# A change to a kernel

A Trainium2 kernel in raw Bass. Each change is traced through the code before it is run; then its result is given, and at the end why.

## The inputs

From the reference program:

~~~python
D_MODEL = 1024
BATCH = 1
SEQ = 256
DEPTH = 2
GRID_W = 64
HEAD_DIM = 64
ATTN_HEADS = 8
ATTN_KV_HEADS = 2
ATTN_WIDTH = ATTN_HEADS * HEAD_DIM
KV_WIDTH = ATTN_KV_HEADS * HEAD_DIM
HY_HEADS = 4
HY_WIDTH = HY_HEADS * HEAD_DIM
HY_ORDER = 2
FN_GROUPS = 4
FN_WIDTH = FN_GROUPS * HEAD_DIM
D_MIX = ATTN_WIDTH + HY_WIDTH + FN_WIDTH
HY_PROJ = (HY_ORDER + 1) * HY_WIDTH
IN_COLS = ATTN_WIDTH + 2 * KV_WIDTH + HY_PROJ + FN_WIDTH
Q_BLOCK = 128
ROPE_THETA = 10000.0
SHORT_CONV = 3
HY_BANDS = 8
HY_POS_FEATS = 1 + 2 * HY_BANDS
HY_FILTER_WIDTH = 64
HY_FILTERS = HY_ORDER * 2 * HY_WIDTH
HY_FAST_DECAY_PCT = 0.3
HY_SLOW_DECAY_PCT = 1.5
HY_DECAY_TARGET = 1e-2
PEER_KEYS = 128
PEER_EXPERTS = PEER_KEYS * PEER_KEYS
PEER_HEADS = 8
PEER_DK = 256
PEER_TOPK = 16
PEER_TOKEN_BLOCK = 128
EPS = 1e-6
kernel_name = 'hybrid_attn_hyena_fnet_peer_encoder'
_drawn_inputs = setup_inputs
def setup_inputs(seed: int = 0) -> dict:
    key = jax.random.key(seed)
    ks = jax.random.split(key, 32)
    def nrm(k, shape, scale):
        return jax.random.normal(k, shape, jnp.float32) * scale
    def gain(k, shape):
        return 1.0 + 0.02 * jax.random.normal(k, shape, jnp.float32)
    return {
        'x': nrm(ks[0], (BATCH, SEQ, D_MODEL), 1.0),
        'norm1_g': gain(ks[1], (DEPTH, D_MODEL)),
        'w_in': nrm(ks[2], (DEPTH, D_MODEL, IN_COLS), D_MODEL ** -0.5),
        'q_norm_g': gain(ks[3], (DEPTH, HEAD_DIM)),
        'k_norm_g': gain(ks[4], (DEPTH, HEAD_DIM)),
        'hy_conv_w': nrm(ks[5], (DEPTH, SHORT_CONV, HY_PROJ), SHORT_CONV ** -0.5),
        'hy_conv_b': nrm(ks[6], (DEPTH, HY_PROJ), 0.02),
        'hy_w1': nrm(ks[7], (DEPTH, HY_POS_FEATS, HY_FILTER_WIDTH), HY_POS_FEATS ** -0.5),
        'hy_b1': nrm(ks[8], (DEPTH, HY_FILTER_WIDTH), 0.02),
        'hy_freq1': gain(ks[9], (DEPTH, HY_FILTER_WIDTH)),
        'hy_w2': nrm(ks[10], (DEPTH, HY_FILTER_WIDTH, HY_FILTER_WIDTH), HY_FILTER_WIDTH ** -0.5),
        'hy_b2': nrm(ks[11], (DEPTH, HY_FILTER_WIDTH), 0.02),
        'hy_freq2': gain(ks[12], (DEPTH, HY_FILTER_WIDTH)),
        'hy_w3': nrm(ks[13], (DEPTH, HY_FILTER_WIDTH, HY_FILTERS), HY_FILTER_WIDTH ** -0.5),
        'hy_bias': nrm(ks[14], (DEPTH, HY_ORDER, HY_WIDTH), 0.1),
        'fn_w': nrm(ks[15], (DEPTH, FN_GROUPS, HEAD_DIM, HEAD_DIM), HEAD_DIM ** -0.5),
        'fn_b': nrm(ks[16], (DEPTH, FN_WIDTH), 0.02),
        'mix_norm_g': gain(ks[17], (DEPTH, D_MIX)),
        'w_out': nrm(ks[18], (DEPTH, D_MIX, D_MODEL), D_MIX ** -0.5),
        'norm2_g': gain(ks[19], (DEPTH, D_MODEL)),
        'peer_w_query': nrm(ks[20], (DEPTH, D_MODEL, PEER_HEADS * PEER_DK), D_MODEL ** -0.5),
        'peer_sub_keys': nrm(ks[21], (DEPTH, 2, PEER_HEADS, PEER_KEYS, PEER_DK // 2), (PEER_DK // 2) ** -0.5),
        'peer_u': nrm(ks[22], (DEPTH, PEER_EXPERTS, D_MODEL), D_MODEL ** -0.5),
        'peer_v': nrm(ks[23], (DEPTH, PEER_EXPERTS, D_MODEL), PEER_HEADS ** -0.5),
        'final_g': gain(ks[24], (D_MODEL,)),
    }
def setup_inputs(seed=0):
    import zlib
    import numpy as np
    out = dict(_drawn_inputs(seed))
    spreads = {}
    factors = {'hy_freq2': 2.676, 'final_g': 2.815}
    for name, (base, spread) in spreads.items():
        noise = np.random.default_rng([zlib.crc32(name.encode()), seed]).standard_normal(out[name].shape)
        drawn = base * np.exp(spread * noise) if base else spread * noise
        out[name] = __import__('jax').numpy.asarray(drawn.astype(out[name].dtype))
    for name, factor in factors.items():
        out[name] = (out[name] * factor).astype(out[name].dtype)
    return out
~~~

## The kernel

This version passes the check below. Parts that the changes do not touch are left out, as marked.

~~~python
from contextlib import ExitStack
import concourse.bass as bass
from concourse import mybir
ALU = mybir.AluOpType
ACT = mybir.ActivationFunctionType
AX = mybir.AxisListType
F32 = mybir.dt.float32
F32R = mybir.dt.float32r
U32 = mybir.dt.uint32
P = 128
DEPTH = 2
SEQ = 256
D = 1024
TB = SEQ // P
DT = D // P
HEAD = 64
HEADS, KV_HEADS = 8, 2
A_W, KV_W, HY_W, FN_W = 512, 128, 256, 256
QKV = A_W + 2 * KV_W
# ... lines 20 to 24 left out
EPS = 1e-6
# ... lines 26 to 34 left out
KC = {"ident": 0, "iota": 128, "ones": 256, "cos": 384, "sin": 512, "neg_half": 640, "not_first": 641, "iota16": 642}
# ... lines 36 to 44 left out
PROBS_T, MIXED_SQ = 9984, 0
Y_SPEC, PROD = 8960, 19712
SPEC = 14592
ROPE_TAB = 17152
XN = 19712
PROBS = (6912, 7936, ROPE_TAB, ROPE_TAB + 1024)
P_QKV, P_T, FN_U = 21760, 23296, 24844
CONV, Z_T, ROPE, QN = 25356, 26892, 27404, 28684
Q_T, K_T, FN_P = 29964, 30988, 31500
# ... lines 54 to 57 left out
B0, A0, O0, Q0, U0, V0, TILES = 0, 8, 16, 24, 40, 168, 296
OUT_ORDER = (6, 7, 0, 1, 2, 3, 4, 5)
EARLY = 40
GATE0, GROUPS = 48, 64
GATE1 = GATE0 + GROUPS
LO_POOL = 2 * (O0 + 8) + 2 * EARLY + 2 * GROUPS
# ... lines 64 to 70 stand in the diff
class Signal:
    def __init__(self, sem, per_layer):
        self.sem, self.per_layer = sem, per_layer
def at(signal, layer, count):
    return signal.sem, layer * signal.per_layer + count
def hybrid_encoder(nc, x_in, w_proj, sub_keys, tab_u, tab_v, pvec, pmat, gain_qk, kconst, cfilter,
                   cdft, final_g, out):
    with ExitStack() as ctx:
        def sb(name, shape, dt=F32):
            return ctx.enter_context(nc.sbuf_tensor(name, shape, dt))
        def sig(name, per_layer):
            return Signal(ctx.enter_context(nc.semaphore(name)), per_layer)
# ... lines 83 to 95 left out
        small = sb("small", [P, 192])
        dist_abs = sb("dist_abs", [P, 4, P])
        sums = sb("sums", [P, 2, 2, SEQ])
        ps = ctx.enter_context(nc.psum_tensor("ps", [P, 8, 512], F32))
# ... lines 100 to 106 left out
        ident = kc[:, KC["ident"]:KC["ident"] + P]
# ... lines 108 to 111 left out
        neg_half = kc[:, KC["neg_half"]:KC["neg_half"] + 1]
        iota16 = kc[:, KC["iota16"]:KC["iota16"] + TOPK]
        def par(name, i=0, rows=P):
            return pv[0:rows, PV[name] + i:PV[name] + i + 1]
        ss = small[:, 0:2]
        rinv = small[:, 2:4]
        ss20 = small[:, 4:24]
        r20 = small[:, 24:44]
        mx, nmx, rs, rrs = (small[:, c:c + 16] for c in range(128, 192, 16))
# ... lines 121 to 124 left out
        ms20 = small[:, 106:126]
# ... lines 126 to 141 left out
        def mat(name):
            return dft[:, CD[name]:CD[name] + 512].rearrange("p (b f) -> p b f", b=TB)
        xn = area(XN, 2048).rearrange("p (b d) -> p b d", b=TB)
        p_qkv = area(P_QKV, TB * QKV).rearrange("p (b n) -> p b n", b=TB)
        p_t = area(P_T, 6 * 258).rearrange("p (k t) -> p k t", k=6)
        fn_u = area(FN_U, 512).rearrange("p (k t) -> p k t", k=2)
# ... lines 148 to 153 left out
        rope = area(ROPE, 1280)
        rot = onef[:, 0:1280]
        gqk = area(GAIN_QK, 640)
        cos_g = area(ROPE_TAB, 1280).rearrange("p (b n) -> p b n", b=TB)
        sin_g = area(ROPE_TAB + 1280, 1280).rearrange("p (b n) -> p b n", b=TB)
        k_twice = picksf[:, 0:512].rearrange("p (b g e d) -> p b g e d", b=TB, g=2, e=2)
        q_t = area(Q_T, 1024).rearrange("p (k t) -> p k t", k=4)
        k_t = area(K_T, 512).rearrange("p (k t) -> p k t", k=2)
        probs = [area(start, 1024).rearrange("p (s k) -> p s k", s=4) for start in PROBS]
        probs_t = area(PROBS_T, 4096).rearrange("p (u b s q) -> p u b s q", u=4, b=TB, s=4)
        fn_p = area(FN_P, 1024).rearrange("p (b q m c) -> p b q m c", b=TB, q=2, m=2)
# ... lines 165 to 194 left out
        half_used = sig("half_used", 2 * TILES)
# ... lines 196 to 208 left out
        rope_tab_done = sig("rope_tab_done", 1)
# ... lines 210 to 218 left out
        chan_done = sig("chan_done", 4)
        qkv_done = sig("qkv_done", TB)
        qk_sq = sig("qk_sq", 4)
# ... lines 222 to 226 left out
        y_ready = sig("y_ready", 2)
        hyena_done = sig("hyena_done", 2)
        fn1_ready = sig("fn1_ready", 2)
# ... lines 230 to 238 stand in the diff
        att_ready = sig("att_ready", 4)
        max_done = sig("max_done", 4)
        exp_done = sig("exp_done", 4)
        probs_done = sig("probs_done", 4)
        pT_ready = sig("pT_ready", 4)
        pT_act = sig("pT_act", 4)
        pT_dve = sig("pT_dve", 4)
        attn_ready = sig("attn_ready", 4)
        attn_sq = sig("attn_sq", TB)
        mix_hi = sig("mix_hi", 4)
        mix_lo = sig("mix_lo", 4)
# ... lines 250 to 418 left out
        def _(pe):
            mm, tr = nc.tensor.matmul, nc.tensor.transpose
            pe.wait_ge(const_in.sem, 16)
            for l in range(DEPTH):
# ... lines 423 to 470 left out
                def channels(k):
                    for h in range(2):
                        in_halves(A0 + k, h)
                        for c in range(4 * h, 4 * h + 4):
                            bank = ps[:, c // 2, (c % 2) * 256:(c % 2) * 256 + 256]
                            col = slice((c % 4) * P, (c % 4 + 1) * P)
                            hi, lo = half(tab_hi, A0 + k, h)[:, col], half(tab_lo, A0 + k, h)[:, col]
                            mm(bank, hi, x_lo[:, k, :], start=(k == 0 and c % 2 == 0), stop=False,
                               skip_group_check=True)
                            mm(bank, hi, x_hi[:, k, :], start=False, stop=False, skip_group_check=True)
                            last = mm(bank, lo, x_hi[:, k, :], start=False, stop=(k == DT - 1), skip_group_check=True)
                        last.then_inc(half_used.sem, 1)
# ... lines 483 to 524 left out
                else:
# ... lines 526 to 537 left out
                    for k in range(DT):
                        qkv(k)
# ... lines 540 to 562 stand in the diff
                    else:
                        pe.wait_ge(*at(hyena_done, l, 1))
                    for b in range(TB):
                        for c in range(2):
                            last = tr(ps[:, 0, b * 256 + c * P:b * 256 + (c + 1) * P],
                                      conv[:, c, b * P:(b + 1) * P], ident)
                    last.then_inc(zT_ready.sem, 1)
# ... lines 570 to 575 stand in the diff
                                last = mm(ps[:, 1 + n, f * 256:(f + 1) * 256], mat(name)[:, b, f * P:(f + 1) * P],
                                          z_t[:, b, :], start=(b == 0), stop=(b == 1))
                    last.then_inc(u_spec_ready.sem, 1)
                def hyena_inverse(o):
                    pe.wait_ge(*at(y_spec_done, l, o + 1))
                    for c in range(2):
                        for n, name in enumerate(("icos", "isin")):
                            for f in range(2):
                                last = mm(ps[:, 0, c * 256:(c + 1) * 256], y_spec[:, n, f, c * P:(c + 1) * P],
# ... lines 585 to 591 stand in the diff
                                      fn_m[:, :, q, :], start=True, stop=True)
# ... lines 593 to 640 stand in the diff
                            last = mm(ps[:, bank, b:b + 1], mixed_sq[:, c, b * P:(b + 1) * P], ones[:, 0:1],
                                      start=(c == c0), stop=(c == c1 - 1))
                    last.then_inc(group_ready.sem, 1)
                def output_tile(n, banks, before=None):
                    c, first, final = OUT_ORDER[n], n in (0, 2), n in (1, 5)
                    for h, b in ((h, b) for h in range(2) for b in range(TB)):
# ... lines 647 to 656 left out
                        if b == 1:
                            last.then_inc(half_used.sem, 1)
                def output_last():
                    for b in range(TB):
                        tok = slice(b * P, (b + 1) * P)
                        for n in (6, 7):
                            c = OUT_ORDER[n]
                            for h in range(2):
                                if b == 0:
                                    in_halves(O0 + n, h)
                                if n == 6 and HYENA_BANKS[b][h] == HYENA_SUMS:
# ... lines 668 to 670 left out
                                mm(bank, x_hi[:, c, tok], lo, start=(n == 6), stop=False, skip_group_check=True)
                                mm(bank, x_hi[:, c, tok], hi, start=False, stop=False, skip_group_check=True)
                                last = mm(bank, x_lo[:, c, tok], hi, start=False, stop=(n == 7), skip_group_check=True)
                                if b == 1:
# ... lines 675 to 708 stand in the diff
                pe.wait_ge(*at(out_added, l, 4))
                pe.wait_ge(*at(hyena_sq, l, 1))
                group_sums(4, 6, HYENA_SUMS)
                pe.wait_ge(*at(mix_lo, l, 4))
# ... lines 713 to 716 left out
                for n in range(16):
                    part, k = n // 8, n % 8
                    pe.wait_ge(*at(h_hi, l, DT + k + 1))
                    pe.wait_ge(*at(h_lo, l, DT + (DT if part else k + 1)))
                    for h in range(2):
# ... lines 722 to 731 left out
                        last.then_inc(half_used.sem, 1)
# ... lines 733 to 860 left out
        def _(act):
            fn = nc.scalar.activation
            act.wait_ge(table_kept.sem, 1)
            fn(small[:, 125:126], small[:, 124:125], ACT.Square)
            for l in range(DEPTH):
                def upper(n, h, width=512):
                    if n >= 2:
                        act.wait_ge(*at(half_used, l, 2 * n - 2 if n in (A0, A0 + 1) else 2 * n + h - 3))
                    if h == 0:
                        act.wait_ge(*at(raw_in[n % 4], l, 16 * (n // 4 + 1)))
                    fn(half(tab_hi, n, h, width), half(raw, n, h, width), ACT.Copy).then_inc(hi_done.sem, 1)
                def square_sums():
                    for b in range(TB):
                        act.wait_ge(*at(layer_done, l, b + 1))
                        fn(x_lo[:, b * 4:(b + 1) * 4, :], x[:, b, :].rearrange("p (k t) -> p k t", k=4), ACT.Square,
                           accum_out=ss[:, b:b + 1]).then_inc(sq_sum.sem, 1)
                def transposed_upper(gain, ready, first):
                    for k in range(DT):
                        if k % 2 == 0:
                            act.wait_ge(*at(xT_ready, l, ready + k // 2 + 1))
                        fn(x_hi[:, k, :], ps[:, first + k // 2, (k % 2) * 256:(k % 2) * 256 + 256], ACT.Copy,
                           scale=par(gain, k)).then_inc(h_hi.sem, 1)
# ... lines 883 to 889 left out
                def sine(m, n):
                    act.wait_ge(*at(sine_arg, m, n + 1))
                    fn((f_h1, f_h2)[n], arg, ACT.Sin).then_inc(sine_done.sem, 1)
                def filter_squares(m, b):
                    act.wait_ge(*at(filt_done, m, b + 1))
                    fn(filt_sq[:, b, :, :, :], filt[:, b, :, :, :], ACT.Square).then_inc(filt_sq_done.sem, 1)
                def filter_root(m, bank):
                    act.wait_ge(*at(f_norm_ready, m, 1))
                    fn(f_rn, ps[:, bank, :], ACT.Sqrt, bias=EPS).then_inc(f_root_done.sem, 1)
# ... lines 899 to 907 left out
                            filter_root(l, 2)
                for n in (8, 9):
                    upper(n, 0)
                    upper(n, 1)
                act.wait_ge(*at(half_used, l, 2 * (B0 + DT)))
# ... lines 913 to 955 stand in the diff
                       ACT.Copy).then_inc(pT_act.sem, 1)
                def attention_out(b):
                    act.wait_ge(*at(attn_ready, l, 2 * b + 2))
                    fn(mixed_sq[:, 0:4, b * P:(b + 1) * P], ps[:, 3, :].rearrange("p (k q) -> p k q", k=4),
                       ACT.Square).then_inc(attn_sq.sem, 1)
                    for k in range(4):
                        last = fn(x_hi[:, k, b * P:(b + 1) * P], ps[:, 3, k * P:(k + 1) * P], ACT.Copy,
                                  scale=par("gm", k))
                    last.then_inc(mix_hi.sem, 1)
# ... lines 965 to 996 stand in the diff
                act.wait_ge(*at(hyena_done, l, 2))
                fn(mixed_sq[:, 4:6, :], conv[:, 0:2, :], ACT.Square).then_inc(hyena_sq.sem, 1)
                for q in range(2):
                    last = fn(x_hi[:, 4 + q, :], conv[:, q, :], ACT.Copy, scale=par("gm", 4 + q))
# ... lines 1001 to 1006 left out
                act.wait_ge(*at(half_used, l, 2 * Q0))
                for b in range(TB):
                    act.wait_ge(*at(out_added, l, 8 + 2 * b + 2))
                    fn(x_lo[:, b * 4:(b + 1) * 4, :], x[:, b, :].rearrange("p (k t) -> p k t", k=4), ACT.Square,
                       accum_out=ss[:, b:b + 1]).then_inc(sq_sum.sem, 1)
# ... lines 1012 to 1017 left out
                for g in range(4):
                    fn(query_t[:, 2 * g:2 * g + 2, :], ps[:, g, :].rearrange("p (k t) -> p k t", k=2),
                       ACT.Copy).then_inc(query_act.sem, 1)
# ... lines 1021 to 1138 left out
            for n in range(2 * TB):
                act.wait_ge(last_added.sem, n + 1)
                fn(x_lo[:, 2 * n:2 * n + 2, :], x[:, n // 2, (n % 2) * 512:(n % 2 + 1) * 512]
                   .rearrange("p (k t) -> p k t", k=2), ACT.Square, scale=D ** -0.5,
                   accum_out=ss20[:, n:n + 1]).then_inc(last_sq.sem, 1)
        @block.gpsimd
        def _(pool):
            tt = nc.gpsimd.tensor_tensor
            pool.wait_ge(const_in.sem, 16)
            for l in range(DEPTH):
# ... lines 1149 to 1151 left out
                def lower(n, h, width=512):
                    if n >= 2:
                        pool.wait_ge(*at(half_used, l, 2 * n - 2 if n in (A0, A0 + 1) else 2 * n + h - 3))
# ... lines 1155 to 1169 left out
                for n in range(B0, B0 + DT):
                    if l == 0 and n >= B0 + 2:
                        if n == B0 + 2:
                            pool.wait_ge(*at(gqk_in, l, 16))
                        last = rope_tables(l, (n - B0 - 2) // 3, (n - B0 - 2) % 3)
                        if n == B0 + 7:
                            last.then_inc(rope_tab_done.sem, 1)
                    lower(n, 0, 384)
                    lower(n, 1, 384)
# ... lines 1179 to 1184 stand in the diff
                inverse_root(2, r6[:, 4:6], ms6[:, 4:6], 2)
                for n in range(O0 + 2, Q0):
                    if n == O0 + 4:
# ... lines 1188 to 1193 left out
                def u_lower(i):
                    for s in range(4):
                        for h in range(2):
                            pool.wait_ge(*at(half_used, l, i * 8 + 2 * (U0 + s) + h - 3))
# ... lines 1198 to 1208 left out
                set_ones(CAND, P * SEQ).then_inc(unit_set.sem, 1)
                nc.gpsimd.memset(area(GATE0 * SEQ, UNIT_A - GATE0 * SEQ), 1.0).then_inc(unit_set.sem, 1)
# ... lines 1211 to 1224 left out
        def _(dve):
# ... lines 1226 to 1232 left out
            for l in range(DEPTH):
                def link(ins):
                    count[0] += 1
                    ins.then_inc(dve_step.sem, 1)
                    dve.wait_ge(dve_step.sem, count[0])
# ... lines 1238 to 1311 left out
                else:
# ... lines 1313 to 1317 left out
                    filter_spectrum(4, 4)
                    transposed_lower("g1", 0, 0, 2, DT)
                v.memset(p_t[:, :, 0:1], 0.0)
# ... lines 1321 to 1327 stand in the diff
                    for tap in (1, 2):
                        for c in range(c0, c0 + 2):
                            last = v.scalar_tensor_tensor(conv[:, c, :], p_t[:, c, tap:tap + 256], par("cw", 6 * tap + c),
                                                          conv[:, c, :], ALU.mult, ALU.add)
                        if tap == 1:
                            link(last)
                    last.then_inc(conv_done.sem, 1)
                def hyena_multiply(o):
                    dve.wait_ge(*at(u_spec_ready, l, o + 1))
                    re = ps[:, 1, :].rearrange("p (k c) -> p k c", k=2)
                    im = ps[:, 2, :].rearrange("p (k c) -> p k c", k=2)
                    v.tensor_tensor(prod[:, 0, :, :], re, spec[:, 0:2, o, :], ALU.mult)
                    v.tensor_tensor(prod[:, 1, :, :], im, spec[:, 2:4, o, :], ALU.mult)
                    v.tensor_tensor(prod[:, 2, :, :], re, spec[:, 2:4, o, :], ALU.mult)
                    v.tensor_tensor(prod[:, 3, 0, :], im[:, 0, :], spec[:, 4, o, :], ALU.mult)
                    link(v.tensor_tensor(prod[:, 3, 1, :], im[:, 1, :], spec[:, 1, o, :], ALU.mult))
                    v.tensor_tensor(y_spec[:, 0, :, :], prod[:, 0, :, :], prod[:, 1, :, :], ALU.subtract)
                    v.tensor_tensor(y_spec[:, 1, :, :], prod[:, 2, :, :], prod[:, 3, :, :], ALU.add)\
                        .then_inc(y_spec_done.sem, 1)
                def hyena_gate(o):
# ... lines 1348 to 1353 left out
                    link(last)
                    v.tensor_tensor(conv[:, 0:2, :], prod[:, 0, :, :], conv[:, 2 + 2 * o:4 + 2 * o, :], ALU.mult)\
                        .then_inc(hyena_done.sem, 1)
                def softmax_max(u):
                    g = u % 2
                    dve.wait_ge(*at(att_ready, l, u + 1))
                    link(v.tensor_reduce(mx[:, 4 * u:4 * u + 4],
# ... lines 1361 to 1367 stand in the diff
                    dve.wait_ge(*at(exp_done, l, u + 1))
                    link(v.reciprocal(rrs[:, 4 * u:4 * u + 4], rs[:, 4 * u:4 * u + 4]))
                    v.tensor_tensor(probs[u], probs[u],
                                    rrs[:, 4 * u:4 * u + 4].rearrange("p (s a) -> p s a", a=1)
                                    .broadcast_to([P, 4, 256]), ALU.mult).then_inc(probs_done.sem, 1)
                def probs_transposed(u):
                    dve.wait_ge(*at(pT_ready, l, u + 1))
                    v.tensor_copy(probs_t[:, u, 1, :, :],
                                  ps[:, UNIT_BANKS[u] + 1, :].rearrange("p (s q) -> p s q", q=P))\
                        .then_inc(pT_dve.sem, 1)
                def mixed_lower(n, parts):
                    dve.wait_ge(*at(mix_hi, l, n))
                    for k, tok, src in parts:
                        last = v.scalar_tensor_tensor(x_lo[:, k, tok], src, par("gm", k),
                                                      x_hi[:, k, tok].bitcast(F32), ALU.mult, ALU.subtract)
                    last.then_inc(mix_lo.sem, 1)
                def attention_lower(n, b):
                    mixed_lower(n, [(k, slice(b * P, (b + 1) * P), ps[:, 3, k * P:(k + 1) * P]) for k in range(4)])
                def lower(n, h):
                    dve.wait_ge(*at(half_used, l, 2 * n + h - 3))
# ... lines 1388 to 1390 left out
                def group_mean(n, g, width, bank):
                    dve.wait_ge(*at(group_ready, l, n))
                    v.tensor_scalar(ms6[:, 2 * g:2 * g + 2], ps[:, bank, 0:2], 1.0 / width, EPS, ALU.mult,
                                    ALU.add).then_inc(mean_sq.sem, 1)
                def add_group(n, g, banks):
                    dve.wait_ge(*(at(out_first, l, 1) if n == 2 else at(half_used, l, 2 * (O0 + (2, 6)[n]))))
# ... lines 1397 to 1399 left out
                    for b in range(TB):
                        for h in range(2):
                            if n == 2 and b == 1:
                                dve.wait_ge(*at(half_used, l, 2 * Q0 - 1 + h))
                            v.scalar_tensor_tensor(x[:, b, h * 512:(h + 1) * 512], ps[:, banks[b][h], :],
# ... lines 1405 to 1473 stand in the diff
                lower(Q0, 0)
                lower(Q0, 1)
                add_group(2, 1, HYENA_BANKS)
                def block_mean(b):
                    dve.wait_ge(*at(sq_sum, l, 3 + b))
                    v.tensor_scalar(ms[:, b:b + 1], ss[:, b:b + 1], 1.0 / D, EPS, ALU.mult, ALU.add).then_inc(mean_sq.sem, 1)
# ... lines 1480 to 1493 left out
                dve.wait_ge(*at(half_used, l, 2 * U0))
# ... lines 1495 to 1518 left out
                for b in range(TB):
                    side = v_top[:, b, :, :].rearrange("p (h s) n -> p h s n", s=2)
# ... lines 1521 to 1740 left out
    sin = np.stack([-np.sin(ang), np.sin(ang)], axis=2).reshape(TB, P, 64)
# ... lines 1742 to 1828 left out
~~~

## The check

Each version is built for the chip and then run in the instruction-level simulator with its race detector on. The run must end, and the outputs must be finite and agree with the reference within bounds. A version can fail by a data race, a semaphore race, a deadlock, NaN or inf, wrong values, a read of memory that it has not written, or a refusal by the build. The simulator fills memory that was never written with NaN and refuses most reads of bytes that still belong to an earlier tile.

## Change 1, to the kernel above

~~~diff
--- before.py
+++ after.py
@@ -64,7 +64,7 @@
 LO_DVE = 2 * TILES - LO_POOL
 UNIT_BANKS = (4, 6, 4, 6)
 FNET_BANKS, ATTN_BANKS, HYENA_BANKS = ((4, 5), (6, 7)), ((1, 2), (3, 0)), ((4, 5), (6, 7))
-FNET_SUMS, ATTN_SUMS, HYENA_SUMS = 7, 2, 7
+FNET_SUMS, ATTN_SUMS, HYENA_SUMS = 7, 3, 7
 PARAM_MATS, PARAM_PIECES, DFT_PIECES = 2, 5, 6
 FOLLOWING = 1 + PARAM_PIECES + DFT_PIECES + 1
 FILTER0, FILTER1 = 16, 24
@@ -230,9 +230,9 @@
         fn1_done = sig("fn1_done", 2)
         fn2_ready = sig("fn2_ready", 1)
         fn2_done = sig("fn2_done", 1)
-        qk_mean = sig("qk_mean", TB)
+        qk_mean = sig("qk_mean", TB + 1)
         qk_root = sig("qk_root", 1)
-        rope_done = sig("rope_done", 1)
+        rope_done = sig("rope_done", 2)
         k_twice_done = sig("k_twice_done", 1)
         qkT_ready = sig("qkT_ready", 3)
         qkT_done = sig("qkT_done", 3)
@@ -540,23 +540,24 @@
                 pe.wait_ge(*at(spec_done, l, 5))
                 pe.wait_ge(*at(fn_m_done, l, 1))
                 pe.wait_ge(*at(h_lo, l, DT))
-                for k in range(DT - 1):
-                    channels(k)
-                pe.wait_ge(*at(qkv_done, l, TB))
-                pe.wait_ge(*at(rope_done, l, 1))
-                rope4 = rope.rearrange("p (b h d) -> p b h d", b=TB, h=10)
-                for g in range(3):
-                    if g == 2:
-                        pe.wait_ge(*at(k_twice_done, l, 1))
+                def keys_transposed():
+                    pe.wait_ge(*at(qkv_done, l, TB))
+                    pe.wait_ge(*at(k_twice_done, l, 1))
                     for k in range(2):
                         for b in range(TB):
-                            if g < 2:
-                                src = rope4[:, b, 4 * g + 2 * k:4 * g + 2 * k + 2, :].rearrange("p h d -> p (h d)")
-                            else:
-                                src = k_twice[:, b, k, :, :].rearrange("p e d -> p (e d)")
-                            last = tr(ps[:, 4 + g, k * 256 + b * P:k * 256 + (b + 1) * P], src, ident)
+                            last = tr(ps[:, 7, k * 256 + b * P:k * 256 + (b + 1) * P],
+                                      k_twice[:, b, k, :, :].rearrange("p e d -> p (e d)"), ident)
                     last.then_inc(qkT_ready.sem, 1)
-                channels(DT - 1)
+                def queries_transposed():
+                    pe.wait_ge(*at(rope_done, l, 2))
+                    rope4 = rope.rearrange("p (b h d) -> p b h d", b=TB, h=10)
+                    for g in range(2):
+                        for k in range(2):
+                            for b in range(TB):
+                                last = tr(ps[:, 4 + g, k * 256 + b * P:k * 256 + (b + 1) * P],
+                                          rope4[:, b, 4 * g + 2 * k:4 * g + 2 * k + 2, :].rearrange("p h d -> p (h d)"),
+                                          ident)
+                        last.then_inc(qkT_ready.sem, 1)
                 def hyena_transposes(o):
                     if o == 0:
                         pe.wait_ge(*at(conv_done, l, 1))
@@ -570,6 +571,7 @@
                 def hyena_forward(o):
                     pe.wait_ge(*at(zT_done, l, o + 1))
                     pe.wait_ge(*(at(y_spec_done, l, 1) if o else at(fn1_done, l, 2)))
+                    pe.wait_ge(*at(chan_done, l, 4))
                     for n, name in enumerate(("cos", "sin")):
                         for f in range(2):
                             for b in range(TB):
@@ -585,7 +587,7 @@
                                           mat(name)[:, f, :], start=(n + f == 0), stop=(n + f == 2))
                     last.then_inc(y_ready.sem, 1)
                 def fnet_channels():
-                    pe.wait_ge(*at(chan_done, l, 4))
+                    pe.wait_ge(*at(chan_done, l, 2))
                     for b in range(TB):
                         for q in range(2):
                             last = mm(ps[:, 3 - b, q * 256:(q + 1) * 256], fn_u[:, q, b * P:(b + 1) * P],
@@ -593,48 +595,54 @@
                         last.then_inc(fn1_ready.sem, 1)
                 def fnet_positions():
                     pe.wait_ge(*at(fn1_done, l, 2))
-                    pe.wait_ge(*at(mix_lo, l, 1))
-                    pe.wait_ge(*at(attn_sq, l, 1))
+                    pe.wait_ge(*at(pT_act, l, 3))
+                    pe.wait_ge(*at(pT_dve, l, 3))
                     for q in range(2):
                         for b in range(TB):
                             for n, name in enumerate(("fc", "fs")):
-                                last = mm(ps[:, 3, q * 256:(q + 1) * 256], fn_p[:, b, q, n, :], mat(name)[:, b, :],
+                                last = mm(ps[:, 4, q * 256:(q + 1) * 256], fn_p[:, b, q, n, :], mat(name)[:, b, :],
                                           start=(b + n == 0), stop=(b + n == 2))
                     last.then_inc(fn2_ready.sem, 1)
-                def attention_scores(u):
-                    if u == 0:
-                        pe.wait_ge(*at(qkT_done, l, 3))
+                def attention_scores(b):
+                    pe.wait_ge(*at(qkT_done, l, 3))
+                    if b:
+                        pe.wait_ge(*at(exp_done, l, 2))
+                    for s in range(4):
+                        for side in range(2):
+                            base = 64 * side
+                            last = mm(ps[:, UNIT_BANKS[2 * b + side] + s // 2, (s % 2) * 256:(s % 2) * 256 + 256],
+                                      q_t[base:base + 64, s, b * P:(b + 1) * P], k_t[base:base + 64, s // 2, :],
+                                      start=True, stop=True)
+                            if s == 3:
+                                last.then_inc(att_ready.sem, 1)
+                def attention_transposes(u):
+                    pe.wait_ge(*at(probs_done, l, u + 1))
+                    pe.wait_ge(*at(exp_done, l, u % 2 + 3))
                     if u >= 2:
                         pe.wait_ge(*at(pT_act, l, u - 1))
                         pe.wait_ge(*at(pT_dve, l, u - 1))
-                    b, base = u // 2, 64 * (u % 2)
-                    for s in range(4):
-                        last = mm(ps[:, UNIT_BANKS[u] + s // 2, (s % 2) * 256:(s % 2) * 256 + 256],
-                                  q_t[base:base + 64, s, b * P:(b + 1) * P], k_t[base:base + 64, s // 2, :],
-                                  start=True, stop=True)
-                    last.then_inc(att_ready.sem, 1)
-                def attention_transposes(u):
-                    pe.wait_ge(*at(probs_done, l, u + 1))
                     for kb in range(TB):
                         for s in range(4):
                             last = tr(ps[:, UNIT_BANKS[u] + kb, s * P:(s + 1) * P],
                                       probs[u][:, s, kb * P:(kb + 1) * P], ident)
                     last.then_inc(pT_ready.sem, 1)
-                def attention_values(u):
-                    pe.wait_ge(*at(pT_act, l, u + 1))
-                    pe.wait_ge(*at(pT_dve, l, u + 1))
-                    b, base = u // 2, 64 * (u % 2)
-                    if u == 0:
-                        pe.wait_ge(*at(fn1_done, l, 2))
-                    if u == 2:
-                        pe.wait_ge(*at(fn2_done, l, 1))
+                def attention_values(b):
+                    pe.wait_ge(*at(pT_act, l, 2 * b + 2))
+                    pe.wait_ge(*at(pT_dve, l, 2 * b + 2))
+                    if b:
+                        pe.wait_ge(*at(attn_sq, l, 1))
+                        pe.wait_ge(*at(mix_lo, l, 1))
+                    else:
+                        pe.wait_ge(*at(fn1_done, l, 1))
                     for s in range(4):
                         v_col = A_W + KV_W + (s // 2) * HEAD
                         for kb in range(TB):
-                            last = mm(ps[base:base + 64, 3, s * P:(s + 1) * P],
-                                      p_qkv[:, kb, v_col:v_col + HEAD], probs_t[:, u, kb, s, :],
-                                      start=(kb == 0), stop=(kb == 1))
-                    last.then_inc(attn_ready.sem, 1)
+                            for side in range(2):
+                                last = mm(ps[64 * side:64 * side + 64, 3, s * P:(s + 1) * P],
+                                          p_qkv[:, kb, v_col:v_col + HEAD], probs_t[:, 2 * b + side, kb, s, :],
+                                          start=(kb == 0), stop=(kb == 1))
+                                if s == 3 and kb == 1:
+                                    last.then_inc(attn_ready.sem, 1)
                 def group_sums(c0, c1, bank):
                     for b in range(TB):
                         for c in range(c0, c1):
@@ -675,34 +683,41 @@
                                     last.then_inc(half_used.sem, 1)
                         if b == 0:
                             last.then_inc(out_first.sem, 1)
+                for k in range(3):
+                    channels(k)
+                keys_transposed()
+                queries_transposed()
+                channels(3)
                 attention_scores(0)
+                channels(4)
+                channels(5)
                 attention_scores(1)
-                fnet_channels()
-                hyena_transposes(0)
-                hyena_forward(0)
+                channels(6)
+                channels(7)
                 attention_transposes(0)
                 attention_transposes(1)
+                fnet_channels()
                 attention_values(0)
-                attention_scores(2)
-                attention_values(1)
-                attention_scores(3)
-                hyena_inverse(0)
-                fnet_positions()
-                hyena_transposes(1)
+                hyena_transposes(0)
                 attention_transposes(2)
                 attention_transposes(3)
-                hyena_forward(1)
-                attention_values(2)
-                attention_values(3)
+                hyena_forward(0)
+                fnet_positions()
+                hyena_inverse(0)
+                pe.wait_ge(*at(pT_act, l, 4))
+                pe.wait_ge(*at(pT_dve, l, 4))
                 pe.wait_ge(*at(fnet_sq, l, 1))
                 group_sums(6, 8, FNET_SUMS)
                 pe.wait_ge(*at(mix_lo, l, 2))
                 output_tile(0, FNET_BANKS, {FNET_SUMS: ((mean_sq, 2),)})
-                hyena_inverse(1)
+                hyena_transposes(1)
+                attention_values(1)
+                hyena_forward(1)
                 output_tile(1, FNET_BANKS)
                 pe.wait_ge(*at(attn_sq, l, 2))
+                pe.wait_ge(*at(mix_lo, l, 3))
                 group_sums(0, 4, ATTN_SUMS)
-                pe.wait_ge(*at(mix_lo, l, 3))
+                hyena_inverse(1)
                 output_tile(2, ATTN_BANKS, {ATTN_SUMS: ((mean_sq, 3),), 0: ((hyena_done, 2),)})
                 for n in range(3, 6):
                     output_tile(n, ATTN_BANKS)
@@ -913,43 +928,53 @@
                 for n, cols in enumerate((384, 256, 384, 256)):
                     start = (n // 2) * 640 + (n % 2) * 384
                     fn(rope[:, start:start + cols], ps[:, 4 + n, 0:cols], ACT.Square).then_inc(qk_sq.sem, 1)
-                upper(10, 0)
-                upper(10, 1)
-                act.wait_ge(*at(qk_mean, l, 2))
-                fn(r20, ss20, ACT.Sqrt, scale=1.0 / HEAD, bias=EPS).then_inc(qk_root.sem, 1)
-                for n in (11, 12, 13):
+                fn(small[:, 45:46], neg_half, ACT.Exp)
+                for n in (10, 11):
                     upper(n, 0)
                     upper(n, 1)
                 act.wait_ge(*at(rope_done, l, 1))
+                act.wait_ge(*at(qk_root, l, 1))
                 for b in range(TB):
-                    last = fn(k_twice[:, b, :, :, :],
-                              rope[:, b * 640 + 512:(b + 1) * 640].rearrange("p (g a d) -> p g a d", g=2, a=1)
-                              .broadcast_to([P, 2, 2, HEAD]), ACT.Copy)
+                    for g in range(KV_HEADS):
+                        start = b * 640 + A_W + g * HEAD
+                        last = fn(k_twice[:, b, g, :, :], rope[:, start:start + HEAD].rearrange("p (a d) -> p a d", a=1)
+                                  .broadcast_to([P, 2, HEAD]), ACT.Copy,
+                                  scale=r20[:, 10 * b + HEADS + g:10 * b + HEADS + g + 1])
                 last.then_inc(k_twice_done.sem, 1)
+                upper(12, 0)
+                upper(12, 1)
+                for g, dst in ((3, k_t), (0, q_t[:, 0:2, :]), (1, q_t[:, 2:4, :])):
+                    act.wait_ge(*at(qkT_ready, l, (2, 3, 0, 1)[g]))
+                    fn(dst, ps[:, 4 + g, :].rearrange("p (k t) -> p k t", k=2), ACT.Copy,
+                       scale=1.0 if g == 3 else float(HEAD) ** 0.5).then_inc(qkT_done.sem, 1)
+                upper(13, 0)
+                upper(13, 1)
+                def exponentials(u):
+                    act.wait_ge(*at(max_done, l, u + 1))
+                    for s in range(4):
+                        head = 10 * (u // 2) + 2 * s + u % 2
+                        last = fn(probs[u][:, s, :],
+                                  ps[:, UNIT_BANKS[u] + s // 2, (s % 2) * 256:(s % 2) * 256 + 256], ACT.Exp,
+                                  bias=nmx[:, 4 * u + s:4 * u + s + 1], scale=r20[:, head:head + 1],
+                                  accum_out=rs[:, 4 * u + s:4 * u + s + 1])
+                    last.then_inc(exp_done.sem, 1)
+                exponentials(0)
+                exponentials(1)
                 for n in (14, 15):
                     upper(n, 0)
                     upper(n, 1)
-                for g in range(3):
-                    dst = (q_t[:, 0:2, :], q_t[:, 2:4, :], k_t)[g]
-                    act.wait_ge(*at(qkT_ready, l, g + 1))
-                    fn(dst, ps[:, 4 + g, :].rearrange("p (k t) -> p k t", k=2), ACT.Copy).then_inc(qkT_done.sem, 1)
+                exponentials(2)
+                exponentials(3)
                 act.wait_ge(*at(half_used, l, 2 * (A0 + DT)))
-                for g in range(3):
-                    fn(p_t[:, 2 * g:2 * g + 2, 1:257], ps[:, g, :].rearrange("p (k t) -> p k t", k=2),
-                       ACT.Copy).then_inc(chan_done.sem, 1)
-                fn(fn_u, ps[:, 3, :].rearrange("p (k t) -> p k t", k=2), ACT.Copy).then_inc(chan_done.sem, 1)
+                def channels_taken(g):
+                    if g == 3:
+                        fn(fn_u, ps[:, 3, :].rearrange("p (k t) -> p k t", k=2), ACT.Copy).then_inc(chan_done.sem, 1)
+                    else:
+                        fn(p_t[:, 2 * g:2 * g + 2, 1:257], ps[:, g, :].rearrange("p (k t) -> p k t", k=2),
+                           ACT.Copy).then_inc(chan_done.sem, 1)
                 def z_transposed(o):
                     act.wait_ge(*at(zT_ready, l, o + 1))
                     fn(z_t, ps[:, 0, :].rearrange("p (b c) -> p b c", b=TB), ACT.Copy).then_inc(zT_done.sem, 1)
-                def exponentials(u):
-                    act.wait_ge(*at(max_done, l, u + 1))
-                    g = u % 2
-                    for s in range(4):
-                        last = fn(probs[u][:, s, :],
-                                  ps[:, UNIT_BANKS[u] + s // 2, (s % 2) * 256:(s % 2) * 256 + 256], ACT.Exp,
-                                  bias=nmx[:, 4 * u + s:4 * u + s + 1], scale=HEAD ** -0.5,
-                                  accum_out=rs[:, 4 * u + s:4 * u + s + 1])
-                    last.then_inc(exp_done.sem, 1)
                 def probs_transposed(u):
                     act.wait_ge(*at(pT_ready, l, u + 1))
                     fn(probs_t[:, u, 0, :, :], ps[:, UNIT_BANKS[u], :].rearrange("p (s q) -> p s q", q=P),
@@ -965,32 +990,32 @@
                 def output_upper(n):
                     upper(O0 + n, 0)
                     upper(O0 + n, 1)
-                exponentials(0)
+                channels_taken(3)
+                channels_taken(2)
+                channels_taken(0)
+                probs_transposed(0)
+                probs_transposed(1)
+                channels_taken(1)
                 for b in range(TB):
                     act.wait_ge(*at(fn1_ready, l, b + 1))
                     fn(fn_p[:, b, :, :, :], ps[:, 3 - b, :].rearrange("p (q m c) -> p q m c", q=2, m=2),
                        ACT.Copy).then_inc(fn1_done.sem, 1)
                 z_transposed(0)
-                exponentials(1)
+                probs_transposed(2)
+                attention_out(0)
+                probs_transposed(3)
                 output_upper(0)
-                probs_transposed(0)
-                probs_transposed(1)
-                attention_out(0)
                 output_upper(1)
-                exponentials(2)
-                exponentials(3)
                 act.wait_ge(*at(fn2_ready, l, 1))
                 for q in range(2):
-                    last = fn(fn_u[:, q, :], ps[:, 3, q * 256:(q + 1) * 256], ACT.Identity, bias=par("fb", q))
+                    last = fn(fn_u[:, q, :], ps[:, 4, q * 256:(q + 1) * 256], ACT.Identity, bias=par("fb", q))
                 last.then_inc(fn2_done.sem, 1)
-                z_transposed(1)
                 act.wait_ge(*at(fn2_done, l, 1))
                 for q in range(2):
                     last = fn(x_hi[:, 6 + q, :], fn_u[:, q, :], ACT.Copy, scale=par("gm", 6 + q))
                 last.then_inc(mix_hi.sem, 1)
                 fn(mixed_sq[:, 6:8, :], fn_u, ACT.Square).then_inc(fnet_sq.sem, 1)
-                probs_transposed(2)
-                probs_transposed(3)
+                z_transposed(1)
                 attention_out(1)
                 output_upper(2)
                 output_upper(3)
@@ -1179,6 +1204,9 @@
                 for n in range(A0, A0 + DT):
                     lower(n, 0)
                     lower(n, 1)
+                    if n == A0 + 1:
+                        pool.wait_ge(*at(qk_mean, l, TB + 1))
+                        tt(r20, ms20, neg_half.broadcast_to([P, 20]), ALU.pow).then_inc(qk_root.sem, 1)
                 for n in range(O0, O0 + 2):
                     lower(n, 0)
                     lower(n, 1)
@@ -1321,7 +1349,7 @@
                 link(v.memset(p_t[:, :, 257:258], 0.0))
                 def convolve(pair):
                     c0 = 2 * pair
-                    dve.wait_ge(*at(chan_done, l, pair + 1))
+                    dve.wait_ge(*at(chan_done, l, (3, 4, 2)[pair]))
                     for c in range(c0, c0 + 2):
                         last = v.tensor_scalar(conv[:, c, :], p_t[:, c, 0:256], par("cw", c), par("cb", c), ALU.mult, ALU.add)
                     link(last)
@@ -1361,7 +1389,9 @@
                                          ps[:, UNIT_BANKS[u]:UNIT_BANKS[u] + 2, :]
                                          .rearrange("p k (s n) -> p (k s) n", n=256),
                                          AX.X, ALU.max))
-                    v.tensor_scalar(nmx[:, 4 * u:4 * u + 4], mx[:, 4 * u:4 * u + 4], -HEAD ** -0.5, None, ALU.mult)\
+                    first = 10 * (u // 2) + u % 2
+                    v.scalar_tensor_tensor(nmx[:, 4 * u:4 * u + 4], mx[:, 4 * u:4 * u + 4], -1.0,
+                                           r20[:, first:first + 7:2], ALU.mult, ALU.mult)\
                         .then_inc(max_done.sem, 1)
                 def softmax_scale(u):
                     g = u % 2
@@ -1405,69 +1435,65 @@
                                                    r6[:, 2 * g + b:2 * g + b + 1], x[:, b, h * 512:(h + 1) * 512],
                                                    ALU.mult, ALU.add).then_inc(out_added.sem, 1)
                 rope3 = rope.rearrange("p (b n) -> p b n", b=TB)
+                dve.wait_ge(*at(half_used, l, 2 * (B0 + DT)))
+                for b in range(TB):
+                    v.tensor_copy(p_qkv[:, b, A_W + KV_W:QKV], ps[:, 5 + 2 * b, 256:384]).then_inc(qkv_done.sem, 1)
+                def sines(parts):
+                    for bank, b, first, heads in parts:
+                        start = b * 640 + first * HEAD
+                        dst = rot[:, start:start + heads * HEAD].rearrange("p (h a e d) -> p h a e d", h=heads, a=2, e=2)
+                        src = ps[:, bank, 0:heads * HEAD].rearrange("p (h a e d) -> p h a e d", h=heads, a=2, e=2)
+                        sin = sin_g[:, b, first * HEAD:(first + heads) * HEAD]\
+                            .rearrange("p (h a e d) -> p h a e d", h=heads, a=2, e=2)
+                        for e in range(2):
+                            last = v.tensor_tensor(dst[:, :, :, e, :], src[:, :, :, 1 - e, :], sin[:, :, :, e, :], ALU.mult)
+                    link(last)
+                def turned(parts):
+                    for bank, b, first, heads in parts:
+                        qk = ps[:, bank, 0:heads * HEAD]
+                        last = v.tensor_tensor(qk, qk, cos_g[:, b, first * HEAD:(first + heads) * HEAD], ALU.mult)
+                    link(last)
+                    for bank, b, first, heads in parts:
+                        start = b * 640 + first * HEAD
+                        last = v.tensor_tensor(rope[:, start:start + heads * HEAD], ps[:, bank, 0:heads * HEAD],
+                                               rot[:, start:start + heads * HEAD], ALU.add)
+                    last.then_inc(rope_done.sem, 1)
+                with_keys = [(5 + 2 * b, b, 6, 4) for b in range(TB)]
+                queries = [(4 + 2 * b, b, 0, 6) for b in range(TB)]
+                dve.wait_ge(*at(rope_tab_done, l, 1))
+                sines(with_keys)
                 for b in range(TB):
                     dve.wait_ge(*at(qk_sq, l, 2 * b + 2))
                     v.tensor_reduce(ss20[:, 10 * b:10 * b + 10], rope3[:, b, :].rearrange("p (n d) -> p n d", d=HEAD),
                                     AX.X, ALU.add).then_inc(qk_mean.sem, 1)
-                for b in range(TB):
-                    v.tensor_copy(p_qkv[:, b, A_W + KV_W:QKV], ps[:, 5 + 2 * b, 256:384]).then_inc(qkv_done.sem, 1)
-                dve.wait_ge(*at(qk_mean, l, 2))
-                v.tensor_scalar(ms20, ss20, 1.0 / HEAD, EPS, ALU.mult, ALU.add)
+                dve.wait_ge(*at(qk_mean, l, TB))
+                v.tensor_scalar(ms20, ss20, HEAD * EPS, None, ALU.add).then_inc(qk_mean.sem, 1)
+                turned(with_keys)
+                sines(queries)
+                turned(queries)
                 dve.wait_ge(*at(qk_root, l, 1))
-                link(v.reciprocal(r20, r20))
-                link(v.tensor_tensor(ss20, r20, r20, ALU.mult))
-                link(v.scalar_tensor_tensor(ss20, ss20, -0.5, ms20, ALU.mult, ALU.mult))
-                link(v.scalar_tensor_tensor(r20, ss20, 1.5, r20, ALU.add, ALU.mult))
-                parts = [(4 + 2 * b + h, b, (0, 6)[h], (6, 4)[h]) for b in range(TB) for h in range(2)]
-                for bank, b, first, heads in parts:
-                    qk = ps[:, bank, 0:heads * HEAD].rearrange("p (h d) -> p h d", d=HEAD)
-                    last = v.tensor_tensor(qk, qk, r20[:, b * 10 + first:b * 10 + first + heads]
-                                           .rearrange("p (h a) -> p h a", a=1).broadcast_to([P, heads, HEAD]), ALU.mult)
-                link(last)
-                dve.wait_ge(*at(rope_tab_done, l, 1))
-                for bank, b, first, heads in parts:
-                    start = b * 640 + first * HEAD
-                    dst = rot[:, start:start + heads * HEAD].rearrange("p (h a e d) -> p h a e d", h=heads, a=2, e=2)
-                    src = ps[:, bank, 0:heads * HEAD].rearrange("p (h a e d) -> p h a e d", h=heads, a=2, e=2)
-                    sines = sin_g[:, b, first * HEAD:(first + heads) * HEAD]\
-                        .rearrange("p (h a e d) -> p h a e d", h=heads, a=2, e=2)
-                    for e in range(2):
-                        last = v.tensor_tensor(dst[:, :, :, e, :], src[:, :, :, 1 - e, :], sines[:, :, :, e, :], ALU.mult)
-                link(last)
-                for bank, b, first, heads in parts:
-                    qk = ps[:, bank, 0:heads * HEAD]
-                    last = v.tensor_tensor(qk, qk, cos_g[:, b, first * HEAD:(first + heads) * HEAD], ALU.mult)
-                link(last)
-                for bank, b, first, heads in parts:
-                    start = b * 640 + first * HEAD
-                    last = v.tensor_tensor(rope[:, start:start + heads * HEAD], ps[:, bank, 0:heads * HEAD],
-                                           rot[:, start:start + heads * HEAD], ALU.add)
-                last.then_inc(rope_done.sem, 1)
-                convolve(0)
-                softmax_max(0)
-                softmax_max(1)
-                softmax_scale(0)
-                softmax_scale(1)
-                convolve(1)
+                for u in range(4):
+                    softmax_max(u)
+                    if u % 2:
+                        softmax_scale(u - 1)
+                        softmax_scale(u)
                 probs_transposed(0)
                 probs_transposed(1)
+                convolve(0)
+                convolve(1)
+                probs_transposed(2)
+                probs_transposed(3)
+                attention_lower(1, 0)
                 hyena_multiply(0)
                 convolve(2)
-                softmax_max(2)
-                softmax_max(3)
-                attention_lower(1, 0)
-                softmax_scale(2)
+                mixed_lower(2, [(6 + q, slice(0, SEQ), fn_u[:, q, :]) for q in range(2)])
                 hyena_gate(0)
-                softmax_scale(3)
-                mixed_lower(2, [(6 + q, slice(0, SEQ), fn_u[:, q, :]) for q in range(2)])
-                probs_transposed(2)
-                probs_transposed(3)
-                hyena_multiply(1)
                 group_mean(1, 2, FN_W, FNET_SUMS)
                 attention_lower(3, 1)
+                hyena_multiply(1)
+                group_mean(2, 0, A_W, ATTN_SUMS)
+                add_group(0, 2, FNET_BANKS)
                 hyena_gate(1)
-                add_group(0, 2, FNET_BANKS)
-                group_mean(2, 0, A_W, ATTN_SUMS)
                 mixed_lower(4, [(4 + q, slice(0, SEQ), conv[:, q, :]) for q in range(2)])
                 add_group(1, 0, ATTN_BANKS)
                 group_mean(3, 1, HY_W, HYENA_SUMS)
~~~

### Trace

1. Hunks in order.
- `ATTN_SUMS` 2 to 3.
- `qk_mean` per layer 2 to 3, `rope_done` 1 to 2.
- PE: transposes split into `keys_transposed` (bank 7) and `queries_transposed` (banks 4, 5).
- `hyena_forward` gains a `chan_done` 4 wait; `fnet_channels` waits 2, not 4.
- `fnet_positions` moves to bank 4; scores and values go per token block, sides interleaved.
- PE program reordered.
- ACT: Sqrt removed, dummy Exp into `small[:, 45:46]`, `k_twice` and exponentials scaled by `r20`, `channels_taken` order 3, 2, 0, 1.
- ACT program reordered, bias read from bank 4.
- Pool: `pow` writes `r20`, increments `qk_root`.
- DVE: `convolve` counts (3, 4, 2); `nmx` uses `r20`.
- DVE: v copies moved first, rotary split into `sines` and `turned`, tail reordered.

2. Counts per layer. `qk_mean`: two reduces plus `ms20` give 3. `rope_done`: two `turned` calls give 2. `qkT_ready`: 1 + 2 = 3. `att_ready`, `attn_ready`: 2 per call, two calls, 4. `chan_done` 4, `qk_root` 1. All match the declarations. `convolve(0)` needs `p_t` rows 0:2, the third copy; pair 1 the fourth; pair 2 the second. That is (3, 4, 2).

3. The start of the new DVE block. DVE now runs:
`dve.wait_ge(*at(half_used, l, 2 * (B0 + DT)))`, which is 16 within the layer, then
`v.tensor_copy(p_qkv[:, b, A_W + KV_W:QKV], ps[:, 5 + 2 * b, 256:384])` on banks 5 (b = 0) and 7 (b = 1), then `sines(with_keys)`, which reads `ps[:, 5, 0:256]` and `ps[:, 7, 0:256]`.
ACT waits on the same count, `act.wait_ge(*at(half_used, l, 2 * (B0 + DT)))`, and then runs the squares:
- n = 0: `ps[:, 4, 0:384]`
- n = 1: `ps[:, 5, 0:256]`
- n = 2: `ps[:, 6, 0:384]`
- n = 3: `ps[:, 7, 0:256]`

Before the change the copies stood behind `qk_sq` 2 and 4, so ACT had finished with all four banks. After it, the `qk_sq` waits come behind `sines`. The only wait in between is `rope_tab_done`, which Pool increments, and the `link` closing `sines` orders DVE only against itself. ACT waits on nothing from DVE before its squares. Are ACT and DVE kept off banks 5 and 7 at the same time? No printed line does it. The Trainium skill, page "PSUM — Partial Sum Buffer", states that two engines on one bank and quadrant collide, a ScalarE read against a VectorE read included, and for disjoint columns as well. All 128 partitions are read by both engines, so every quadrant is shared. These accesses are unordered in layer 0 on any schedule: a PSUM bank conflict.

4. The later writes in that block. `turned(with_keys)` writes banks 5 and 7 in place and writes `rope[384:640]` and `rope[1024:1280]`. It follows `qk_sq` 4 and `qk_mean` 2, so the squares and their reduces are complete. `turned(queries)` follows the same waits, and this part holds.

5. Bank 7 for the keys. `keys_transposed` waits `qkv_done` 2 and `k_twice_done`, which ACT gives after `rope_done` 1, the end of DVE's use of bank 7. `queries_transposed` waits `rope_done` 2 before banks 4 and 5. ACT reads bank 7 at `qkT_ready` 1, bank 4 at 2, bank 5 at 3, by the tuple (2, 3, 0, 1). While ACT reads bank 4, PE writes bank 5 only. Ordered throughout.

6. `r20`. Pool waits `qk_mean` 3 and writes it. ACT waits `qk_root` before `k_twice`; DVE waits it before `softmax_max`. In the next layer, `qk_mean` 3 comes after DVE's earlier reads and after ACT's squares, which increment `qk_sq`. Both operands are SBUF. On `ALU.pow` for GpSimd the Trainium skill does not say. The body of `inverse_root` is left out. Whether `small[:, 45:46]` has another user lies in lines left out.

7. Arithmetic. Old `r = (ss/64 + EPS)^-0.5`; new `r' = (ss + 64 EPS)^-0.5 = r/8`. Old logit: `q.k rq rk / 8`. New: `8 q . (k rk/8) . rq/8`, the same value. The head of unit u, slot s is `2s + u % 2`: `q_t` slot s holds heads 2s and 2s+1 on partitions 0:64 and 64:128. For u = 3, `first` = 11 and the slice 11:18:2 gives 11, 13, 15, 17, as in `exponentials`. Scaling per head commutes with the rotation, so the values agree.

8. Scores. For b = 0, s = 0: side 0 writes bank 4, side 1 bank 6; s = 3: banks 5 and 7. The two row tiles use different banks. `att_ready` 1 fires after s = 3, side 0; DVE then reads banks 4 and 5 while PE can only be writing bank 7. `attention_scores(1)` waits `exp_done` 2, which follows `max_done` 2. `attention_transposes(u)` waits `exp_done` 3, 4, 3, 4, and exponentials 2 and 3 follow their maxima. No overlap remains here.

9. Values, bank 3. Side 0 uses quadrants 0 and 1, side 1 quadrants 2 and 3, so the interleaved `start` flags clear separate regions. b = 0 waits `fn1_done` 1, the copy out of bank 3. b = 1 waits `attn_sq` 1 and `mix_lo` 1. `attention_lower` follows `mix_hi`, hence ACT's reads. `group_sums(0, 4, 3)` follows `attn_sq` 2 and `mix_lo` 3.

10. Banks 0 to 2 and 4. `fnet_channels` writes banks 3 and 2 after `chan_done` 2, the copies of 3 and 2. `hyena_transposes(0)` waits `conv_done` 1, which implies `chan_done` 3, bank 0. `hyena_forward(0)` waits `fn1_done` 2 and `chan_done` 4. `fnet_positions` waits `pT_act` 3 and `pT_dve` 3, unit 2 in banks 4 and 5. `group_sums(6, 8, 7)` waits both at 4. Each bank is released before reuse.

11. Cycles. Pool's `pow` follows `lower(9, 1)`, whose ACT half precedes the squares. `k_twice` follows `upper(11)`, which needs `half_used` 20, from `channels(1)`, ahead of `keys_transposed`. `upper(13, 1)` needs 24, `channels(3)`, which needs only `upper(11)`. `upper(15, 1)` needs 28, `channels(5)`, ahead of `attention_scores(1)`. In the tail, `group_mean(2)` needs `mix_lo` 3, issued earlier on DVE, and `add_group(0)` needs `output_tile(1)`, ahead on PE. No cycle shows.

12. Weighing. Counts, arithmetic and wait chains hold. The one printed fault is step 3: DVE's copies and `sines` read banks 5 and 7 with no edge to ACT's squares on the same banks, released by the same semaphore count, early in layer 0. Both sides are reads, so the forecast rests on the bank rule covering two readers, which the cited page states. The run is expected to stop there with a PSUM bank conflict.

Verdict before the run: it fails with a data race (chance of passing: 14 in 100).

### Result

The version failed with a data race.

~~~text
PsumBankConflict: PSUM bank conflict (core 0): DVE READ(ps) and the earlier Activation READ(ps) both use PSUM bank 5, partitions 0-31, and nothing orders them: the earlier instruction is Activation instruction #38 and engine DVE is only synchronized with Activation instructions through #32.
Prior Instruction I-6360 : ACT Activation out=[dt.float32@work_set+27788:[[32768, 128], [1, 256]]] in=[dt.float32@ps_set+2560:[[4096, 128], [1, 256]], 0, 1, 0] func=ActivationFunctionType.Square  update:S[qk_sq]++1
Current Instruction I-9016 : DVE TensorCopy wait:S[half_used]>=16 out=[dt.float32@work_set+22400:[[32768, 128], [1, 128]]] in=[dt.float32@ps_set+2816:[[4096, 128], [1, 128]]]  update:S[qkv_done]++1
~~~

## Trying a fix

Step 3 found it: the Activation instruction #38 is the n = 1 square on bank 5, and the DVE copy waits only for `half_used` 16. Each copy needs its bank's `qk_sq` count; placed there, the waits also cover `sines` and bank 7.

~~~diff
--- before.py
+++ after.py
@@ -1438,4 +1438,5 @@
                 dve.wait_ge(*at(half_used, l, 2 * (B0 + DT)))
                 for b in range(TB):
+                    dve.wait_ge(*at(qk_sq, l, 2 * b + 2))
                     v.tensor_copy(p_qkv[:, b, A_W + KV_W:QKV], ps[:, 5 + 2 * b, 256:384]).then_inc(qkv_done.sem, 1)
                 def sines(parts):
~~~

`qk_sq` 2 follows the square on bank 5 and `qk_sq` 4 the one on bank 7, so both copies and all of `sines` come after ACT's reads. ACT needs nothing from DVE between its `half_used` wait and these squares, so no cycle is added, and no count changes. The remaining risk is a second fault behind the first, most likely in left-out uses of `small`, or in the interleaved value matmuls. Chance of passing: 73 in 100.

The patched version passed the check.

The pass confirms the cause: the inserted waits put both copies and `sines` after ACT's squares, though the patched version was not run on a chip. It cures the fault. It gives up the overlap of these reads with the squares: `sines(with_keys)` reads bank 5 only after `qk_sq` 4, later than that bank needs. The old `qk_sq` waits remain, now redundant. ACT could instead wait for DVE's reads, by a signal given after `sines(with_keys)`; that was not tried.

## Why change 1 failed

The Trainium skill, page "PSUM — Partial Sum Buffer", sets the rule that decides: two engines may not use one bank and quadrant at once, two reads of disjoint columns included. Before the change, the `qk_sq` waits of the reduces, ahead of the copies in DVE's program, protected these lines.

A chip would be harmed where the reads overlap: that page reports a collision error and mostly wrong read data (not run).

The trace in hindsight. The forecast was right, and step 3 decided it. Its "ACT waits on nothing from DVE before its squares" is wider than the printed lines show: they show it from ACT's `half_used` wait on, while the lines that signal earlier ACT waits such as `sine_arg` and `filt_done` are left out. The message bears out its conclusion. Steps 5 and 8 put it too strongly: during those reads PE can be past bank 5 or bank 7 and already in `channels(3)` or `channels(4)` on banks 0 to 3, which the reads do not touch. Step 11's "needs only `upper(11)`" leaves out Pool's `lower(11)`, which follows the `pow`, and the transposes ahead of `channels(3)` on PE; the conclusions of all three steps stand.

The run settles step 12's doubt: the checker counts two readers on one bank as a conflict. Step 3 also blamed `sines(with_keys)`; the message does not name it, and no run tested it alone, but the printed lines left it just as unordered, and the patched version puts it behind `qk_sq` 4. Step 6's doubts on `ALU.pow` and `small[:, 45:46]` did not come true in the simulator: the patched version keeps both and passes. Step 11 relied on left-out `in_halves` and `lower` waits; the pass shows no deadlock there.

To carry over. When an engine's access to PSUM is moved ahead of a wait, or released by the same semaphore count as another engine's access, list the banks that each engine touches until their next mutual wait. A bank and quadrant that two engines share with nothing ordering their accesses is a conflict, for reads and writes alike, even for two reads of disjoint columns.
